# A change to a kernel

A Trainium2 kernel in Tile for eight cores. Each change is traced through the code before it is run; then its result is given, and at the end why.

## The inputs

From the reference program:

~~~python
D_MODEL = 1024
BATCH = 1
SEQ = 512
DEPTH = 4
N_MIXERS = 3
HEAD_DIM = 64
N_HEADS = D_MODEL // HEAD_DIM
Q_BLOCK = 128
NSA_KV_GROUPS = 4
NSA_CMP_LEN = 32
NSA_CMP_STRIDE = 16
NSA_CMP_HIDDEN = 256
NSA_SEL_LEN = 64
NSA_TOP_N = 16
NSA_WINDOW = 512
NSA_IN_DIM = N_HEADS * HEAD_DIM + 6 * NSA_KV_GROUPS * HEAD_DIM + 3 * N_HEADS
SB_IN_DIM = 3 * N_HEADS * HEAD_DIM
SWA_KV_HEADS = 2
SWA_WINDOW = 128
SWA_IN_DIM = (N_HEADS + 2 * SWA_KV_HEADS) * HEAD_DIM
D_FF = 2816
CONV_WIDTH = 3
RMS_EPS = 1e-6
NEG_INF = -1e30
SEL_FORCE = 1e4
N_NSA_LAYERS = (DEPTH + 2) // 3
N_SB_LAYERS = (DEPTH + 1) // 3
N_SWA_LAYERS = DEPTH // 3
kernel_name = "hybrid_nsa_stickbreak_swasink_convffn"
_drawn_inputs = setup_float32
def setup_float32(seed: int = 0) -> dict:
    key = jax.random.key(0)
    ks = jax.random.split(key, 20)
    f32 = jnp.float32
    hd = N_HEADS * HEAD_DIM
    def nrm(k, shape, fan_in):
        return jax.random.normal(k, shape, f32) * fan_in ** -0.5
    return {
        'x': jax.random.normal(ks[0], (BATCH, SEQ, D_MODEL), f32),
        'norm_g': 1.0 + 0.1 * jax.random.normal(ks[1], (DEPTH, 4, D_MODEL), f32),
        'nsa_w_in': nrm(ks[2], (N_NSA_LAYERS, D_MODEL, NSA_IN_DIM), D_MODEL),
        'nsa_cmp_pos': 0.1 * jax.random.normal(ks[3], (N_NSA_LAYERS, 2, NSA_CMP_LEN, HEAD_DIM), f32),
        'nsa_cmp_w1': nrm(ks[4], (N_NSA_LAYERS, 2, NSA_CMP_LEN * HEAD_DIM, NSA_CMP_HIDDEN), NSA_CMP_LEN * HEAD_DIM),
        'nsa_cmp_w2': nrm(ks[5], (N_NSA_LAYERS, 2, NSA_CMP_HIDDEN, HEAD_DIM), NSA_CMP_HIDDEN),
        'nsa_w_out': nrm(ks[6], (N_NSA_LAYERS, hd, D_MODEL), hd),
        'sb_w_in': nrm(ks[7], (N_SB_LAYERS, D_MODEL, SB_IN_DIM), D_MODEL),
        'sb_w_out': nrm(ks[8], (N_SB_LAYERS, hd, D_MODEL), hd),
        'swa_w_in': nrm(ks[9], (N_SWA_LAYERS, D_MODEL, SWA_IN_DIM), D_MODEL),
        'swa_sinks': 0.5 * jax.random.normal(ks[10], (N_SWA_LAYERS, N_HEADS), f32),
        'swa_w_out': nrm(ks[11], (N_SWA_LAYERS, hd, D_MODEL), hd),
        'ffn_w_up': nrm(ks[12], (DEPTH, D_MODEL, 2 * D_FF), D_MODEL),
        'ffn_conv_w': nrm(ks[13], (DEPTH, CONV_WIDTH, 2 * D_FF), CONV_WIDTH),
        'ffn_conv_b': 0.02 * jax.random.normal(ks[14], (DEPTH, 2 * D_FF), f32),
        'ffn_w_down': nrm(ks[15], (DEPTH, D_FF, D_MODEL), D_FF),
    }
def setup_float32(seed=0):
    import zlib
    import numpy as np
    out = dict(_drawn_inputs(seed))
    spreads = {}
    factors = {}
    for name, (base, spread) in spreads.items():
        noise = np.random.default_rng([zlib.crc32(name.encode()), seed]).standard_normal(out[name].shape)
        drawn = base * np.exp(spread * noise) if base else spread * noise
        out[name] = jnp.asarray(drawn.astype(out[name].dtype))
    for name, factor in factors.items():
        out[name] = (out[name] * factor).astype(out[name].dtype)
    return out
def setup_inputs():
    return {k: jnp.asarray(v).astype(jnp.bfloat16) for k, v in setup_float32(0).items()}
~~~

## The kernel

This version passes the check below.

~~~python
import ml_dtypes
import numpy as np
import concourse.bass as bass
from concourse import mybir
BF = mybir.dt.bfloat16
F32 = mybir.dt.float32
ACTF = mybir.ActivationFunctionType
OP = mybir.AluOpType
AX = mybir.AxisListType
RG = [list(range(8))]
NEG = -1.0e30
D, S, H, DH, FF = 1024, 512, 16, 64, 2816
FC = FF // 8
EPS = 1e-6
JP = [128, 128, 96]
def input_shard_spec():
    return {"x": (None, ("core_a", "core_b", "hbm"), None)}
def _host_tables():
    p = np.arange(128)
    x = np.arange(512)
    ident = np.eye(128, dtype=np.float32)
    pair = (p[:, None] % 64 == p[None, :] % 64).astype(np.float32)
    mdiag = np.where(p[None, :] >= p[:, None], 0.0, NEG)
    mstrict = np.where(p[None, :] > p[:, None], 0.0, NEG)
    mlow = np.where(p[None, :] < p[:, None], 0.0, NEG)
    ntri = np.where(p[:, None] >= p[None, :], -1.0, 0.0)
    n = np.arange(32)
    cmpm = np.where(x[None, :] >= 16 * n[:, None] + 31, 0.0, NEG)
    cmpm[31] = NEG
    cmpm = np.concatenate([cmpm, np.zeros((96, 512))], 0)
    bfc = np.concatenate([ident, mdiag, mstrict, mlow, ntri, cmpm], 1).astype(np.float32)
    f32c = pair.astype(np.float32)
    slopes = 2.0 ** (-8.0 * np.arange(1, 17) / 16)
    core = np.zeros((8, 128, 1600), np.float32)
    for c in range(8):
        for hh in range(2):
            s = slopes[2 * c + hh]
            b = np.where(x[None, :] - 384 <= p[:, None], s * (x[None, :] - 384.0), NEG)
            core[c, :, hh * 512:(hh + 1) * 512] = b
            y = np.arange(256)
            dist = 128 + p[:, None] - y[None, :]
            w = np.where((dist >= 0) & (dist < 128), s * (y[None, :] - 128.0), NEG)
            core[c, :, 1024 + hh * 256:1024 + (hh + 1) * 256] = w
            o = 1536 + hh * 16
            for j in range(4):
                core[c, :, o + j] = s * (128 * j + p)
                core[c, :, o + 4 + j] = -s * 128 * j
            core[c, :32, o + 8] = s * (16 * n + 31)
    t = np.arange(512).reshape(4, 128).T
    cb = np.zeros((8, 128, 2, 4, 32), np.float32)
    for c in range(8):
        for hh in range(2):
            s = slopes[2 * c + hh]
            cb[c, :, hh] = np.where(t[:, :, None] >= (16 * n + 31)[None, None, :], s * (16 * n + 31.0)[None, None, :], NEG)
    cb[..., 31] = NEG
    return bfc, f32c, core, cb.reshape(8, 128, 256)
def kernel(tc, ins, outs):
    nc = tc.nc
    out = outs[0]
    V, A, P, T, SP = nc.vector, nc.scalar, nc.gpsimd, nc.tensor, nc.sync
    from contextlib import ExitStack
    es = ExitStack()
    with es:
        const = es.enter_context(tc.sbuf_pool(name="const", bufs=1))
        wp = es.enter_context(tc.sbuf_pool(name="wp", bufs=1))
        st = es.enter_context(tc.sbuf_pool(name="st", bufs=1))
        land = es.enter_context(tc.sbuf_pool(name="land", bufs=1))
        psum = es.enter_context(tc.psum_pool(name="psum", bufs=8))
        def ps(shape=None, dt=F32):
            return psum.tile(shape or [128, 512], dt, name="ps", tag="ps")
        A.preload_act_table_set("natural_log_exp_and_others")
        pid = SP.partition_id()
        bfc_h, f32c_h, core_h, cb_h = _host_tables()
        t_bfc = nc.inline_tensor(bfc_h.astype(ml_dtypes.bfloat16), name="t_bfc")
        t_pair = nc.inline_tensor(f32c_h, name="t_pair")
        t_core = nc.inline_tensor(core_h, name="t_core")
        t_cb = nc.inline_tensor(cb_h, name="t_cb")
        xb = const.tile([128, 512], BF, name="xb")
        for hf in range(2):
            SP.dma_start(out=xb[hf * 64:(hf + 1) * 64, :], in_=ins["x"][0, :, hf * 512:(hf + 1) * 512])
        pair = const.tile([128, 128], F32, name="pair")
        SP.dma_start(out=pair[:], in_=t_pair[:, :])
        def load_g(l):
            g = wp.tile([128, 4, 512], BF, name="g", tag="g", bufs=2)
            for hf in range(2):
                src = ins["norm_g"][l, :, hf * 512:(hf + 1) * 512]
                SP.dma_start(out=g[hf * 64:(hf + 1) * 64, :, :], in_=src.unsqueeze(0).broadcast_to([64, 4, 512]))
            return g
        gts = {0: load_g(0)}
        bfc = const.tile([128, 1152], BF, name="bfc")
        SP.dma_start(out=bfc[:], in_=t_bfc[:, :])
        ident = bfc[:, 0:128]
        mdiag = bfc[:, 128:256]
        mstrict = bfc[:, 256:384]
        mlow = bfc[:, 384:512]
        ntri = bfc[:, 512:640]
        cmpm = bfc[:, 640:1152]
        nones = const.tile([128, 128], BF, name="nones")
        V.memset(nones[:], -1.0)
        def wslice(w, c0, n, nm, j=None):
            a = w[j, :, c0] if j is not None else w[:, c0]
            return a.rearrange("(k p) c -> p k c", p=128)
        def load_nsa_in(j):
            w = wp.tile([128, 8, 646], BF, name="w_in", tag="w_in", bufs=1)
            W = ins["nsa_w_in"]
            kv = [1024 + t * 256 + (pid // 2) * 64 for t in range(6)]
            def ld(dst0, src0, n):
                SP.dma_start(out=w[:, :, dst0:dst0 + n],
                             in_=W[j, :, bass.ds(src0, n)].rearrange("(k p) c -> p k c", p=128))
            ld(0, pid * 128, 128)
            ld(128, pid * 128 + 64, 64)
            ld(192, pid * 128, 64)
            ld(256, kv[2], 64)
            ld(320, kv[4], 64)
            ld(384, kv[0], 64)
            ld(448, kv[1], 64)
            ld(512, kv[3], 64)
            ld(576, kv[5], 64)
            ld(640, 2560 + pid * 6, 6)
            return w
        def load_nsa_cmp(j):
            w1 = wp.tile([128, 32, 256], BF, name="w1", tag="w1", bufs=1)
            for c in range(2):
                SP.dma_start(out=w1[c * 64:(c + 1) * 64, :, :],
                             in_=ins["nsa_cmp_w1"][j, c].rearrange("(l d) h -> d l h", d=64))
            w2 = wp.tile([128, 2, 2, 64], BF, name="w2", tag="w2", bufs=1)
            for c in range(2):
                SP.dma_start(out=w2[:, c, :, :], in_=ins["nsa_cmp_w2"][j, c].rearrange("(m p) d -> p m d", p=128))
            pos = wp.tile([32, 128], BF, name="pos", tag="pos", bufs=1)
            for c in range(2):
                SP.dma_start(out=pos[:, c * 64:(c + 1) * 64], in_=ins["nsa_cmp_pos"][j, c])
            return w1, w2, pos
        def load_sb_in():
            w = wp.tile([128, 8, 384], BF, name="w_in", tag="w_in", bufs=1)
            for t in range(3):
                SP.dma_start(out=w[:, :, t * 128:(t + 1) * 128],
                             in_=ins["sb_w_in"][0, :, bass.ds(t * 1024 + pid * 128, 128)].rearrange("(k p) c -> p k c", p=128))
            return w
        def load_swa_in():
            w = wp.tile([128, 8, 320], BF, name="w_in", tag="w_in", bufs=1)
            W = ins["swa_w_in"]
            kg = (pid // 4) * 64
            for d0, s0, n in [(0, pid * 128, 128), (128, 1024 + kg, 64), (192, 1024 + kg, 64), (256, 1152 + kg, 64)]:
                SP.dma_start(out=w[:, :, d0:d0 + n], in_=W[0, :, bass.ds(s0, n)].rearrange("(k p) c -> p k c", p=128))
            return w
        def load_wo(W, j):
            w = wp.tile([128, 8, 1024], BF, name="wo", tag="wo", bufs=1)
            SP.dma_start(out=w[:], in_=W[j].rearrange("(k p) c -> p k c", p=128))
            return w
        def load_up(l):
            w = wp.tile([128, 8, 2, FC], BF, name="wup", tag="wup", bufs=1)
            for gv in range(2):
                SP.dma_start(out=w[:, :, gv, :],
                             in_=ins["ffn_w_up"][l, :, bass.ds(gv * FF + pid * FC, FC)].rearrange("(k p) c -> p k c", p=128))
            return w
        def load_down(l):
            ws = []
            W = ins["ffn_w_down"][l].rearrange("(r q) c -> q r c", q=FC)
            for j in range(3):
                w = wp.tile([128, 8, 1024], BF, name="wd", tag="wd", bufs=3)
                n = JP[j]
                SP.dma_start(out=w[0:n, :, :], in_=W[j * 128:j * 128 + n])
                ws.append(w)
            return ws
        w_in0 = load_nsa_in(0)
        cmp0 = load_nsa_cmp(0)
        core = const.tile([128, 1600], F32, name="core")
        SP.dma_start(out=core[:], in_=t_core[bass.ds(pid, 1)].rearrange("o p f -> (o p) f"))
        cbt = const.tile([128, 2, 4, 32], F32, name="cbt")
        SP.dma_start(out=cbt[:].rearrange("p a b c -> p (a b c)"), in_=t_cb[bass.ds(pid, 1)].rearrange("o p f -> (o p) f"))
        bm = [core[:, hh * 512:(hh + 1) * 512] for hh in range(2)]
        bsw = [core[:, 1024 + hh * 256:1024 + (hh + 1) * 256] for hh in range(2)]
        col = [core[:, 1536 + hh * 16:1536 + (hh + 1) * 16] for hh in range(2)]
        wo0 = load_wo(ins["nsa_w_out"], 0)
        cp = const.tile([16, 2, FC], BF, name="cp")
        for gv in range(2):
            SP.dma_start(out=cp[0:12, gv, :], in_=ins["ffn_conv_w"][:, :, bass.ds(gv * FF + pid * FC, FC)].rearrange("l k c -> (l k) c"))
            SP.dma_start(out=cp[12:16, gv, :], in_=ins["ffn_conv_b"][:, bass.ds(gv * FF + pid * FC, FC)])
        snk = const.tile([128, 2], BF, name="snk")
        SP.dma_start(out=snk[:], in_=ins["swa_sinks"][0:1, bass.ds(pid * 2, 2)].broadcast_to([128, 2]))
        sink = const.tile([128, 2], F32, name="sink")
        V.tensor_copy(sink[:], snk[:])
        cpt = const.tile([128, 2, 3, 16], F32, name="cpt")
        for gv in range(2):
            for j in range(3):
                n = JP[j]
                pt = ps([128, 16], BF)
                T.transpose(pt[0:n, :], cp[:, gv, j * 128:j * 128 + n], ident[0:16, 0:16])
                V.tensor_copy(cpt[0:n, gv, j, :], pt[0:n, :])
        ag = [[land.tile([128, 8, 8, 64], BF, name=f"ag{k}")] for k in range(2)]
        aa = [land.tile([128, 8, 64], BF, name=f"aa{k}") for k in range(2)]
        fa = [[land.tile([128, 8, 64], BF, name=f"fa{k}_{j}") for j in range(3)] for k in range(2)]
        fin = ag[0][0][:].rearrange("p r k f -> p r (k f)")
        shared = [b[0][:] for b in ag] + [b[:] for b in aa] + [t[:] for b in fa for t in b]
        cc = es.enter_context(tc.collective(replica_groups=RG, shared_outs=shared, sems=40))
        semi = [0]
        def exchange(dst, src, **kw):
            s = cc.sems[semi[0]]
            semi[0] += 1
            inc = cc.remote_dma_broadcast_einops(dst, src, remote_sem=s, **kw)
            cc.wait_inc(s, inc, acquire=[dst])
        h = st.tile([128, 512], F32, name="h", tag="h", bufs=2)
        V.tensor_copy(h[:], xb[:])
        def small(shape, nm, dt=F32):
            return st.tile(shape, dt, name=nm, tag=nm, bufs=2)
        def sumsq(src):
            junk = st.tile([128, 512], BF, name="sqj", tag="sqj", bufs=1)
            ss = small([128, 1], "ss")
            A.activation(junk[:], src, ACTF.Square, accum_out=ss[:])
            return ss
        eps_t = const.tile([128, 1], F32, name="eps_t")
        V.memset(eps_t[:], EPS)
        nag = [0]
        def prenorm_gather(h, g_ap):
            ss = sumsq(h[:])
            hg = st.tile([128, 512], BF, name="hg", tag="hg", bufs=2)
            V.tensor_tensor(hg[:], h[:], g_ap, OP.mult)
            pr = ps([128, 64])
            T.matmul(pr[:], lhsT=ss[:].to_broadcast([128, 128]), rhs=pair[:, 0:64], start=True, stop=True)
            ln = small([128, 64], "ln64")
            A.activation(ln[:], pr[:], ACTF.Ln, bias=eps_t[:], scale=1.0 / D)
            rs = small([128, 64], "rs64")
            A.activation(rs[:], ln[:], ACTF.Exp, scale=-0.5)
            pt = ps([128, 4, 2, 64], BF)
            for c in range(4):
                T.transpose(pt[:, c, :, :].rearrange("p a b -> p (a b)"), hg[:, c * 128:(c + 1) * 128], ident)
            hs = st.tile([128, 8, 64], BF, name="hs", tag="hs", bufs=2)
            for hf in range(2):
                V.tensor_tensor(hs[:, hf * 4:(hf + 1) * 4, :], pt[:, :, hf, :],
                                rs[:].unsqueeze(1).broadcast_to([128, 4, 64]), OP.mult)
            buf = ag[nag[0] % 2][0]
            nag[0] += 1
            exchange(buf[:], hs[:], repeat="R p k f -> S p R k f")
            return buf
        def postnorm(u, h, g_ap):
            ss = sumsq(u[:])
            ug = st.tile([128, 512], F32, name="ug", tag="ug", bufs=1)
            V.tensor_tensor(ug[:], u[:], g_ap, OP.mult)
            pr = ps([128, 1])
            T.matmul(pr[:], lhsT=pair[:], rhs=ss[:], start=True, stop=True)
            ln = small([128, 1], "ln1")
            A.activation(ln[:], pr[:], ACTF.Ln, bias=eps_t[:], scale=1.0 / D)
            rs = small([128, 1], "rs1")
            A.activation(rs[:], ln[:], ACTF.Exp, scale=-0.5)
            hn = st.tile([128, 512], F32, name="h", tag="h", bufs=2)
            V.scalar_tensor_tensor(hn[:], ug[:], rs[:], h[:], OP.mult, OP.add)
            return hn
        def proj_cm(hb, w, c0, n, toks=True):
            o = ps()
            for k in range(8):
                T.matmul(o[0:n, :], lhsT=w[:, k, c0:c0 + n], rhs=hb[:, :, k, :], start=(k == 0), stop=(k == 7))
            return o
        def proj_tm(hb, w, c0, n, i):
            o = ps()
            for k in range(8):
                for r in range(2):
                    T.matmul(o[r * 64:(r + 1) * 64, 0:n], lhsT=hb[:, 2 * i + r, k, :], rhs=w[:, k, c0:c0 + n],
                             start=(k == 0), stop=(k == 7))
            return o
        def act_tile(nm, shape, dt=BF, bufs=1):
            return st.tile(shape, dt, name=nm, tag=nm, bufs=bufs)
        def max_cols(Sps, bias, m):
            junk = st.tile([128, 512], BF, name="mxj", tag="mxj", bufs=2)
            n = Sps.shape[-1]
            V.tensor_tensor_reduce(junk[:, 0:n], Sps, bias, 1.0, -1.0e29, OP.add, OP.max, m)
        def out_proj(oT, wo, cnt):
            dst = aa[cnt % 2]
            exchange(dst[:], oT[:], rearrange="R p (S f) -> S p R f", sizes={"f": 64})
            u = ps()
            for r in range(8):
                for hf in range(2):
                    T.matmul(u[hf * 64:(hf + 1) * 64, :], lhsT=dst[:, r, :], rhs=wo[:, r, hf * 512:(hf + 1) * 512],
                             start=(r == 0), stop=(r == 7))
            return u
        def softmax_T(q, kT, vaug, j_keys, negm, sb, tag, mask, O, nb):
            pass
        def nsa(hb, w, cmpw, wo, cnt):
            w1, w2, pos = cmpw
            qT = act_tile("qT", [128, 512])
            qsT = act_tile("qsT", [128, 512])
            kT = act_tile("kT", [128, 512])
            cT = act_tile("cT", [128, 512])
            pc = proj_cm(hb, w, 384, 128)
            V.tensor_copy(cT[:], pc[:])
            pq = proj_cm(hb, w, 0, 128)
            A.mul(qT[:], pq[:], 0.125)
            pk = proj_cm(hb, w, 256, 128)
            A.copy(kT[:], pk[:])
            pqs = proj_cm(hb, w, 128, 128)
            A.mul(qsT[:], pqs[:], 0.125)
            vS = act_tile("vS", [128, 4, 65])
            vW = act_tile("vW", [128, 4, 65])
            V.memset(vS[:, :, 64:65], 1.0)
            V.memset(vW[:, :, 64:65], 1.0)
            gt = act_tile("gt", [128, 4, 6], F32)
            for i in range(4):
                pv = proj_tm(hb, w, 512, 134, i)
                V.tensor_copy(vS[:, i, 0:64], pv[:, 0:64])
                V.tensor_copy(vW[:, i, 0:64], pv[:, 64:128])
                A.activation(gt[:, i, :], pv[:, 128:134], ACTF.Exp, scale=-1.0)
            V.tensor_scalar(gt[:], gt[:], 1.0, None, OP.add)
            V.reciprocal(gt[:], gt[:])
            posT = act_tile("posT", [128, 32], BF)
            pp = ps([128, 32], BF)
            T.transpose(pp[:], pos[:], ident[0:32, 0:32])
            V.tensor_copy(posT[:], pp[:])
            flat = act_tile("flat", [128, 32, 31])
            for lo in range(2):
                win = cT[:, 0:496].rearrange("p (n l) -> p l n", l=16) if lo == 0 else cT[:, 16:512].rearrange("p (n l) -> p l n", l=16)
                V.tensor_tensor(flat[:, lo * 16:(lo + 1) * 16, :], win,
                                posT[:, lo * 16:(lo + 1) * 16].unsqueeze(2).broadcast_to([128, 16, 31]), OP.add)
            hid_ps = [ps([128, 2, 32]) for _ in range(2)]
            for m in range(2):
                for l in range(32):
                    for c in range(2):
                        T.matmul(hid_ps[c][:, m, 0:31], lhsT=w1[c * 64:(c + 1) * 64, l, m * 128:(m + 1) * 128],
                                 rhs=flat[c * 64:(c + 1) * 64, l, :], start=(l == 0), stop=(l == 31))
            hid = act_tile("hid", [128, 2, 2, 32])
            he = act_tile("he", [128, 2, 2, 32], F32)
            for c in range(2):
                A.activation(he[:, c, :, 0:31], hid_ps[c][:, :, 0:31], ACTF.Exp, scale=-1.0)
                V.tensor_scalar(he[:, c, :, 0:31], he[:, c, :, 0:31], 1.0, None, OP.add)
                V.reciprocal(he[:, c, :, 0:31], he[:, c, :, 0:31])
                V.tensor_tensor(hid[:, c, :, 0:31], hid_ps[c][:, :, 0:31], he[:, c, :, 0:31], OP.mult)
            pck = ps([64, 32])
            pcv = ps([32, 64])
            for m in range(2):
                T.matmul(pck[:, 0:31], lhsT=w2[:, 0, m, :], rhs=hid[:, 0, m, 0:31], start=(m == 0), stop=(m == 1))
            for m in range(2):
                T.matmul(pcv[0:31, :], lhsT=hid[:, 1, m, 0:31], rhs=w2[:, 1, m, :], start=(m == 0), stop=(m == 1))
            ckT = act_tile("ckT", [64, 32])
            V.tensor_copy(ckT[:, 0:31], pck[:, 0:31])
            cv = act_tile("cv", [32, 65])
            V.memset(cv[:, 64:65], 1.0)
            V.tensor_copy(cv[0:31, 0:64], pcv[0:31, :])
            qsrc = {(0, 1): qT[0:64], (1, 1): qsT[0:64], (0, 2): qsT[64:128], (1, 2): qT[64:128],
                    (0, 0): qT[0:64], (1, 0): qsT[0:64]}
            ksrc = {1: kT[0:64], 2: kT[64:128]}
            PT = {}
            for hh in range(2):
                for b in (1, 2):
                    q, k = qsrc[hh, b], ksrc[b]
                    m = small([128, 4], "m4")
                    for i in range(4):
                        sp_ = ps()
                        n = (i + 1) * 128
                        T.matmul(sp_[:, 0:n], lhsT=q[:, i * 128:(i + 1) * 128], rhs=k[:, 0:n], start=True, stop=True)
                        max_cols(sp_[:, 0:n], bm[hh][:, 512 - n:512], m[:, i:i + 1])
                    nm = small([128, 4], "nm4", BF)
                    V.scalar_tensor_tensor(nm[:], m[:], -1.0, col[hh][:, 4:8], OP.mult, OP.add)
                    pts = []
                    for j in range(4):
                        tp = ps()
                        n = 512 - 128 * j
                        T.matmul(tp[:, 0:n], lhsT=k[:, j * 128:(j + 1) * 128], rhs=q[:, j * 128:512], start=True, stop=False)
                        T.matmul(tp[:, 0:128], lhsT=ident, rhs=mdiag, start=False, stop=False)
                        for i in range(j, 4):
                            T.matmul(tp[:, (i - j) * 128:(i - j + 1) * 128], lhsT=nm[:, i:i + 1].to_broadcast([128, 128]),
                                     rhs=ident, start=False, stop=(i == 3))
                        pt = st.tile([128, n], BF, name=f"pt{j}", tag=f"pt{j}", bufs=4)
                        A.activation(pt[:], tp[:, 0:n], ACTF.Exp, bias=col[hh][:, j:j + 1])
                        pts.append(pt)
                    PT[hh, b] = pts
            for hh in range(2):
                q = qsrc[hh, 0]
                m = small([128, 4], "m4")
                sp_ = ps([128, 4, 32])
                for i in range(4):
                    T.matmul(sp_[:, i, 0:31], lhsT=q[:, i * 128:(i + 1) * 128], rhs=ckT[:, 0:31], start=True, stop=True)
                for i in range(4):
                    max_cols(sp_[:, i, 0:31], cbt[:, hh, i, 0:31], m[:, i:i + 1])
                nm = small([128, 4], "nm4", BF)
                V.tensor_scalar(nm[:], m[:], -1.0, None, OP.mult)
                tp = ps()
                T.matmul(tp[0:31, :], lhsT=ckT[:, 0:31], rhs=q, start=True, stop=False)
                T.matmul(tp[0:31, :], lhsT=ident[0:31, 0:31], rhs=cmpm[0:31, :], start=False, stop=False)
                for i in range(4):
                    T.matmul(tp[0:31, i * 128:(i + 1) * 128], lhsT=nm[:, i:i + 1].to_broadcast([128, 31]), rhs=ident,
                             start=False, stop=(i == 3))
                pt = st.tile([32, 512], BF, name="ptc", tag="ptc", bufs=2)
                A.activation(pt[0:31, :], tp[0:31, :], ACTF.Exp, bias=col[hh][0:31, 8:9])
                PT[hh, 0] = pt
            oT = act_tile("oT", [128, 512])
            po = ps()
            for i in range(4):
                O = ps([128, 6, 65])
                for hh in range(2):
                    T.matmul(O[:, hh * 3, :], lhsT=PT[hh, 0][0:31, i * 128:(i + 1) * 128], rhs=cv[0:31, :], start=True, stop=True)
                    for b, v in ((1, vS), (2, vW)):
                        for j in range(i + 1):
                            T.matmul(O[:, hh * 3 + b, :], lhsT=PT[hh, b][j][:, (i - j) * 128:(i - j + 1) * 128],
                                     rhs=v[:, j, :], start=(j == 0), stop=(j == i))
                cf = small([128, 6], "cf")
                V.tensor_scalar(cf[:], O[:, :, 64], 1e-30, None, OP.max)
                V.reciprocal(cf[:], cf[:])
                V.tensor_tensor(cf[:], cf[:], gt[:, i, :], OP.mult)
                on = st.tile([128, 3, 2, 64], BF, name="on", tag="on", bufs=2)
                V.tensor_tensor(on[:].rearrange("p b h d -> p h b d"), O[:, :, 0:64].rearrange("p (h b) d -> p h b d", h=2),
                                cf[:].rearrange("p (h b) -> p h b", h=2).unsqueeze(3).broadcast_to([128, 2, 3, 64]), OP.mult)
                for b in range(3):
                    T.matmul(po[:, i * 128:(i + 1) * 128], lhsT=on[:, b, :, :].rearrange("p h d -> p (h d)"), rhs=ident,
                             start=(b == 0), stop=(b == 2))
            V.tensor_copy(oT[:], po[:])
            return out_proj(oT, wo, cnt)
        def sb(hb, w, wo, cnt):
            qT = act_tile("qT", [128, 512])
            kT = act_tile("kT", [128, 512])
            pq = proj_cm(hb, w, 0, 128)
            A.mul(qT[:], pq[:], 0.125)
            pk = proj_cm(hb, w, 128, 128)
            V.tensor_copy(kT[:], pk[:])
            v = act_tile("v", [128, 4, 128])
            for i in range(4):
                pv = proj_tm(hb, w, 256, 128, i)
                V.tensor_copy(v[:, i, :], pv[:, 0:128])
            zs, sps = {}, {}
            for hh in range(2):
                q, k = qT[hh * 64:(hh + 1) * 64], kT[hh * 64:(hh + 1) * 64]
                big = [ps(), ps(), ps()]
                zt = [big[0][:, :], big[1][:, 0:384], big[2][:, 0:256], big[1][:, 384:512]]
                for j in range(4):
                    n = 512 - 128 * j
                    T.matmul(zt[j], lhsT=k[:, j * 128:(j + 1) * 128], rhs=q[:, j * 128:512], start=(j < 3), stop=True, skip_group_check=True)
                    T.matmul(zt[j][:, 0:128], lhsT=ident, rhs=mstrict, start=False, stop=True, skip_group_check=True)
                zs[hh] = zt
            for hh in range(2):
                for j in range(4):
                    n = 512 - 128 * j
                    s_ = st.tile([128, n], BF, name=f"pt{j}", tag=f"pt{j}", bufs=4)
                    A.activation(s_[:], zs[hh][j], ACTF.Softplus)
                    sps[hh, j] = s_
            aT = {}
            for hh in range(2):
                for j in (3, 2, 1, 0):
                    n = 512 - 128 * j
                    zt = zs[hh][j]
                    for jj in range(3, j, -1):
                        T.matmul(zt[:, (jj - j) * 128:], lhsT=nones[:], rhs=sps[hh, jj][:], start=False, stop=True, skip_group_check=True)
                    T.matmul(zt, lhsT=ntri, rhs=sps[hh, j][:], start=False, stop=True, skip_group_check=True)
            for hh in range(2):
                for j in (3, 2, 1, 0):
                    n = 512 - 128 * j
                    a_ = st.tile([128, n], BF, name=f"at{j}", tag=f"at{j}", bufs=2)
                    A.activation(a_[:], zs[hh][j], ACTF.Exp)
                    aT[hh, j] = a_
            po = ps()
            for hh in range(2):
                for j in range(4):
                    T.matmul(po[hh * 64:(hh + 1) * 64, j * 128:512], lhsT=v[:, j, hh * 64:(hh + 1) * 64], rhs=aT[hh, j][:],
                             start=(j == 0), stop=(j == 3))
            oT = act_tile("oT", [128, 512])
            V.tensor_copy(oT[:], po[:])
            return out_proj(oT, wo, cnt)
        def swa(hb, w, wo, cnt):
            qT = act_tile("qT", [128, 512])
            kT = act_tile("kT", [128, 512])
            pq = proj_cm(hb, w, 0, 128)
            A.mul(qT[:], pq[:], 0.125)
            pk = proj_cm(hb, w, 128, 128)
            V.tensor_copy(kT[:], pk[:])
            v = act_tile("vS", [128, 4, 65])
            V.memset(v[:, :, 64:65], 1.0)
            for i in range(4):
                pv = proj_tm(hb, w, 256, 64, i)
                V.tensor_copy(v[:, i, 0:64], pv[:, 0:64])
            PT, sk = {}, {}
            for hh in range(2):
                q, k = qT[hh * 64:(hh + 1) * 64], kT[hh * 64:(hh + 1) * 64]
                m = small([128, 4], "m4")
                for i in range(4):
                    sp_ = ps()
                    x0 = 128 if i == 0 else 0
                    T.matmul(sp_[:, x0:256], lhsT=q[:, i * 128:(i + 1) * 128], rhs=k[:, (i - 1) * 128 + x0:(i + 1) * 128], start=True, stop=True)
                    max_cols(sp_[:, x0:256], bsw[hh][:, x0:256], m[:, i:i + 1])
                skt = small([128, 4], "skt")
                V.tensor_scalar(skt[:], col[hh][:, 0:4], sink[:, hh:hh + 1], None, OP.add)
                ma = small([128, 4], "ma4")
                V.tensor_tensor(ma[:], m[:], col[hh][:, 4:8], OP.subtract)
                V.tensor_tensor(ma[:], ma[:], skt[:], OP.max)
                nm = small([128, 4], "nm4", BF)
                V.tensor_scalar(nm[:], ma[:], -1.0, None, OP.mult)
                V.tensor_tensor(skt[:], skt[:], nm[:], OP.add)
                es_ = small([128, 4], "esk")
                A.activation(es_[:], skt[:], ACTF.Exp)
                sk[hh] = es_
                pts = []
                for j in range(4):
                    tp = ps()
                    n = 256 if j < 3 else 128
                    T.matmul(tp[:, 0:n], lhsT=k[:, j * 128:(j + 1) * 128], rhs=q[:, j * 128:j * 128 + n], start=True, stop=False)
                    T.matmul(tp[:, 0:128], lhsT=ident, rhs=mdiag, start=False, stop=False)
                    if j < 3:
                        T.matmul(tp[:, 128:256], lhsT=ident, rhs=mlow, start=False, stop=False)
                    for i in range(j, min(j + 2, 4)):
                        T.matmul(tp[:, (i - j) * 128:(i - j + 1) * 128], lhsT=nm[:, i:i + 1].to_broadcast([128, 128]),
                                 rhs=ident, start=False, stop=(i == min(j + 1, 3)))
                    pt = st.tile([128, 256], BF, name=f"pw{j}", tag=f"at{j}", bufs=2)
                    A.activation(pt[:, 0:n], tp[:, 0:n], ACTF.Exp, bias=col[hh][:, j:j + 1])
                    pts.append(pt)
                PT[hh] = pts
            oT = act_tile("oT", [128, 512])
            po = ps()
            for i in range(4):
                O = ps([128, 2, 65])
                for hh in range(2):
                    js = [i - 1, i] if i else [0]
                    for j in js:
                        T.matmul(O[:, hh, :], lhsT=PT[hh][j][:, (i - j) * 128:(i - j + 1) * 128], rhs=v[:, j, :],
                                 start=(j == js[0]), stop=(j == i))
                cf = small([128, 2], "cf2")
                for hh in range(2):
                    V.tensor_tensor(cf[:, hh:hh + 1], O[:, hh, 64:65], sk[hh][:, i:i + 1], OP.add)
                V.reciprocal(cf[:], cf[:])
                on = st.tile([128, 2, 64], BF, name="on2", tag="on2", bufs=2)
                V.tensor_tensor(on[:], O[:, :, 0:64], cf[:].unsqueeze(2).broadcast_to([128, 2, 64]), OP.mult)
                T.matmul(po[:, i * 128:(i + 1) * 128], lhsT=on[:].rearrange("p h d -> p (h d)"), rhs=ident, start=True, stop=True)
            V.tensor_copy(oT[:], po[:])
            return out_proj(oT, wo, cnt)
        def ffn(hb, l, wup, wd):
            dsts = fa[l % 2]
            for j in range(3):
                n = JP[j]
                ys = []
                for gv in (1, 0):
                    o = ps()
                    for k in range(8):
                        T.matmul(o[0:n, :], lhsT=wup[:, k, gv, j * 128:j * 128 + n], rhs=hb[:, :, k, :], start=(k == 0), stop=(k == 7))
                    y = st.tile([128, 512], F32, name="y", tag="y", bufs=4)
                    c = lambda t: cpt[0:n, gv, j, t:t + 1]
                    A.activation(y[0:n, :], o[0:n, :], ACTF.Identity, bias=c(12 + l), scale=c(3 * l + 2))
                    V.scalar_tensor_tensor(y[0:n, 1:], o[0:n, 0:511], c(3 * l + 1), y[0:n, 1:], OP.mult, OP.add)
                    V.scalar_tensor_tensor(y[0:n, 2:], o[0:n, 0:510], c(3 * l), y[0:n, 2:], OP.mult, OP.add)
                    ys.append(y)
                sg = st.tile([128, 512], F32, name="sg", tag="sg", bufs=2)
                A.activation(sg[0:n, :], ys[1][0:n, :], ACTF.Silu)
                gT = st.tile([128, 512], BF, name="gT", tag="gT", bufs=2)
                V.tensor_tensor(gT[0:n, :], sg[0:n, :], ys[0][0:n, :], OP.mult)
                exchange(dsts[j][0:n], gT[0:n, :], rearrange="R p (S f) -> S p R f", sizes={"f": 64})
            u = ps()
            for j in range(3):
                n = JP[j]
                for r in range(8):
                    for hf in range(2):
                        T.matmul(u[hf * 64:(hf + 1) * 64, :], lhsT=dsts[j][0:n, r, :], rhs=wd[j][0:n, r, hf * 512:(hf + 1) * 512],
                                 start=(j == 0 and r == 0), stop=(j == 2 and r == 7))
            return u
        w_cur = (w_in0, cmp0, wo0)
        for l in range(4):
            g = gts[l]
            hb = prenorm_gather(h, g[:, 0, :])
            wup = load_up(l)
            wd = load_down(l)
            w_in, cmpw, wo = w_cur
            if l in (0, 3):
                u = nsa(hb, w_in, cmpw, wo, l)
            elif l == 1:
                u = sb(hb, w_in, wo, l)
            else:
                u = swa(hb, w_in, wo, l)
            h = postnorm(u, h, g[:, 1, :])
            hb = prenorm_gather(h, g[:, 2, :])
            if l < 3:
                gts[l + 1] = load_g(l + 1)
                if l == 0:
                    w_cur = (load_sb_in(), None, load_wo(ins["sb_w_out"], 0))
                elif l == 1:
                    w_cur = (load_swa_in(), None, load_wo(ins["swa_w_out"], 0))
                else:
                    w_cur = (load_nsa_in(1), load_nsa_cmp(1), load_wo(ins["nsa_w_out"], 1))
            u = ffn(hb, l, wup, wd)
            h = postnorm(u, h, g[:, 3, :])
        hf16 = st.tile([128, 512], BF, name="hf16", tag="hg", bufs=2)
        V.tensor_copy(hf16[:], h[:])
        exchange(fin, hf16[:], repeat="R p f -> S p R f")
        for hf in range(2):
            SP.dma_start(out=out[0, :, hf * 512:(hf + 1) * 512].rearrange("(r p) f -> p r f", p=64),
                         in_=fin[hf * 64:(hf + 1) * 64, :, :])
~~~

## The check

Each version is built for the chip and then run in the instruction-level simulator with its race detector on. The run must end, and the outputs must be finite and agree with the reference within bounds. A version can fail by a data race, a semaphore race, a deadlock, NaN or inf, wrong values, a read of memory that it has not written, or a refusal by the build. The simulator fills memory that was never written with NaN and refuses most reads of bytes that still belong to an earlier tile. Tile gives a tile its slot at its first write; tiles of one tag take their slots in the order in which the code first writes them, while other ready work may be reordered; a deadlock over slots is found when the kernel is built.

## Change 1, to the kernel above

~~~diff
--- before.py
+++ after.py
@@ -101,22 +101,20 @@
             a = w[j, :, c0] if j is not None else w[:, c0]
             return a.rearrange("(k p) c -> p k c", p=128)
         def load_nsa_in(j):
-            w = wp.tile([128, 8, 646], BF, name="w_in", tag="w_in", bufs=1)
+            w = wp.tile([128, 8, 518], BF, name="w_in", tag="w_in", bufs=1)
             W = ins["nsa_w_in"]
             kv = [1024 + t * 256 + (pid // 2) * 64 for t in range(6)]
             def ld(dst0, src0, n):
                 SP.dma_start(out=w[:, :, dst0:dst0 + n],
                              in_=W[j, :, bass.ds(src0, n)].rearrange("(k p) c -> p k c", p=128))
+            ld(256, kv[0], 64)
+            ld(320, kv[1], 64)
             ld(0, pid * 128, 128)
-            ld(128, pid * 128 + 64, 64)
-            ld(192, pid * 128, 64)
-            ld(256, kv[2], 64)
-            ld(320, kv[4], 64)
-            ld(384, kv[0], 64)
-            ld(448, kv[1], 64)
-            ld(512, kv[3], 64)
-            ld(576, kv[5], 64)
-            ld(640, 2560 + pid * 6, 6)
+            ld(128, kv[2], 64)
+            ld(192, kv[4], 64)
+            ld(384, kv[3], 64)
+            ld(448, kv[5], 64)
+            ld(512, 2560 + pid * 6, 6)
             return w
         def load_nsa_cmp(j):
             w1 = wp.tile([128, 32, 256], BF, name="w1", tag="w1", bufs=1)
@@ -137,10 +135,10 @@
                              in_=ins["sb_w_in"][0, :, bass.ds(t * 1024 + pid * 128, 128)].rearrange("(k p) c -> p k c", p=128))
             return w
         def load_swa_in():
-            w = wp.tile([128, 8, 320], BF, name="w_in", tag="w_in", bufs=1)
+            w = wp.tile([128, 8, 256], BF, name="w_in", tag="w_in", bufs=1)
             W = ins["swa_w_in"]
             kg = (pid // 4) * 64
-            for d0, s0, n in [(0, pid * 128, 128), (128, 1024 + kg, 64), (192, 1024 + kg, 64), (256, 1152 + kg, 64)]:
+            for d0, s0, n in [(0, pid * 128, 128), (128, 1024 + kg, 64), (192, 1152 + kg, 64)]:
                 SP.dma_start(out=w[:, :, d0:d0 + n], in_=W[0, :, bass.ds(s0, n)].rearrange("(k p) c -> p k c", p=128))
             return w
         def load_wo(W, j):
@@ -153,17 +151,59 @@
                 SP.dma_start(out=w[:, :, gv, :],
                              in_=ins["ffn_w_up"][l, :, bass.ds(gv * FF + pid * FC, FC)].rearrange("(k p) c -> p k c", p=128))
             return w
-        def load_down(l):
-            ws = []
+        def load_down(l, j):
             W = ins["ffn_w_down"][l].rearrange("(r q) c -> q r c", q=FC)
-            for j in range(3):
-                w = wp.tile([128, 8, 1024], BF, name="wd", tag="wd", bufs=3)
-                n = JP[j]
-                SP.dma_start(out=w[0:n, :, :], in_=W[j * 128:j * 128 + n])
-                ws.append(w)
-            return ws
-        w_in0 = load_nsa_in(0)
-        cmp0 = load_nsa_cmp(0)
+            w = wp.tile([128, 8, 1024], BF, name=f"wd{j}", tag=f"wd{j}", bufs=1)
+            n = JP[j]
+            SP.dma_start(out=w[0:n, :, :], in_=W[j * 128:j * 128 + n])
+            return w
+        WT = {}
+        gates_n = [0]
+        def gate(src, chain):
+            gates_n[0] += 1
+            t = const.tile([1, 8], BF, name=f"gate{gates_n[0]}")
+            SP.dma_start(out=t[0:1, 0:2], in_=src)
+            if chain:
+                SP.dma_start(out=t[0:1, 4:6], in_=t[0:1, 0:2])
+        mix_in = [lambda: load_nsa_in(0), load_sb_in, load_swa_in, lambda: load_nsa_in(1)]
+        mix_out = [("nsa_w_out", 0), ("sb_w_out", 0), ("swa_w_out", 0), ("nsa_w_out", 1)]
+        def fetch(what, l):
+            if what == "in":
+                WT["in", l] = mix_in[l]()
+            elif what == "cmp":
+                WT["cmp", l] = load_nsa_cmp(0 if l == 0 else 1)
+            elif what == "wo":
+                WT["wo", l] = load_wo(ins[mix_out[l][0]], mix_out[l][1])
+            elif what == "up":
+                WT["up", l] = load_up(l)
+            elif what == "g":
+                gts[l] = load_g(l)
+            else:
+                WT[what, l] = load_down(l, what)
+        plan = {
+            ("M", 0): [("cmp", 0), ("wo", 0), ("up", 0), (0, 0)],
+            ("X", 0): [(1, 0)],
+            ("F", 0): [(2, 0), ("g", 1), ("in", 1)],
+            ("Y", 0): [("wo", 1)],
+            ("M", 1): [("up", 1), (0, 1)],
+            ("X", 1): [(1, 1)],
+            ("F", 1): [(2, 1), ("g", 2), ("in", 2)],
+            ("Y", 1): [("wo", 2)],
+            ("M", 2): [("up", 2), (0, 2)],
+            ("X", 2): [(1, 2)],
+            ("F", 2): [(2, 2), ("g", 3), ("in", 3)],
+            ("Y", 2): [("cmp", 3)],
+            ("M", 3): [("wo", 3), ("up", 3), (0, 3), (1, 3)],
+            ("X", 3): [(2, 3)],
+            ("F", 3): [],
+            ("Y", 3): [],
+        }
+        def run_plan(seg, l, src):
+            if plan[seg, l]:
+                gate(src, seg in "XY")
+                for what, ll in plan[seg, l]:
+                    fetch(what, ll)
+        fetch("in", 0)
         core = const.tile([128, 1600], F32, name="core")
         SP.dma_start(out=core[:], in_=t_core[bass.ds(pid, 1)].rearrange("o p f -> (o p) f"))
         cbt = const.tile([128, 2, 4, 32], F32, name="cbt")
@@ -171,7 +211,6 @@
         bm = [core[:, hh * 512:(hh + 1) * 512] for hh in range(2)]
         bsw = [core[:, 1024 + hh * 256:1024 + (hh + 1) * 256] for hh in range(2)]
         col = [core[:, 1536 + hh * 16:1536 + (hh + 1) * 16] for hh in range(2)]
-        wo0 = load_wo(ins["nsa_w_out"], 0)
         cp = const.tile([16, 2, FC], BF, name="cp")
         for gv in range(2):
             SP.dma_start(out=cp[0:12, gv, :], in_=ins["ffn_conv_w"][:, :, bass.ds(gv * FF + pid * FC, FC)].rearrange("l k c -> (l k) c"))
@@ -187,11 +226,11 @@
                 pt = ps([128, 16], BF)
                 T.transpose(pt[0:n, :], cp[:, gv, j * 128:j * 128 + n], ident[0:16, 0:16])
                 V.tensor_copy(cpt[0:n, gv, j, :], pt[0:n, :])
-        ag = [[land.tile([128, 8, 8, 64], BF, name=f"ag{k}")] for k in range(2)]
+        ag = [land.tile([128, 8, 8, 64], BF, name=f"ag{k}") for k in range(2)]
         aa = [land.tile([128, 8, 64], BF, name=f"aa{k}") for k in range(2)]
         fa = [[land.tile([128, 8, 64], BF, name=f"fa{k}_{j}") for j in range(3)] for k in range(2)]
-        fin = ag[0][0][:].rearrange("p r k f -> p r (k f)")
-        shared = [b[0][:] for b in ag] + [b[:] for b in aa] + [t[:] for b in fa for t in b]
+        fin = ag[0][:].rearrange("p r k f -> p r (k f)")
+        shared = [b[:] for b in ag] + [b[:] for b in aa] + [t[:] for b in fa for t in b]
         cc = es.enter_context(tc.collective(replica_groups=RG, shared_outs=shared, sems=40))
         semi = [0]
         def exchange(dst, src, **kw):
@@ -228,7 +267,7 @@
             for hf in range(2):
                 V.tensor_tensor(hs[:, hf * 4:(hf + 1) * 4, :], pt[:, :, hf, :],
                                 rs[:].unsqueeze(1).broadcast_to([128, 4, 64]), OP.mult)
-            buf = ag[nag[0] % 2][0]
+            buf = ag[nag[0] % 2]
             nag[0] += 1
             exchange(buf[:], hs[:], repeat="R p k f -> S p R k f")
             return buf
@@ -250,6 +289,12 @@
             for k in range(8):
                 T.matmul(o[0:n, :], lhsT=w[:, k, c0:c0 + n], rhs=hb[:, :, k, :], start=(k == 0), stop=(k == 7))
             return o
+        def proj_pair(hb, w, c0, c1):
+            o = ps()
+            for k in range(8):
+                for t, c in ((0, c0), (1, c1)):
+                    T.matmul(o[t * 64:(t + 1) * 64, :], lhsT=w[:, k, c:c + 64], rhs=hb[:, :, k, :], start=(k == 0), stop=(k == 7))
+            return o
         def proj_tm(hb, w, c0, n, i):
             o = ps()
             for k in range(8):
@@ -266,6 +311,8 @@
         def out_proj(oT, wo, cnt):
             dst = aa[cnt % 2]
             exchange(dst[:], oT[:], rearrange="R p (S f) -> S p R f", sizes={"f": 64})
+            run_plan("X", cnt, oT[0:1, 0:2])
+            wo = WT["wo", cnt]
             u = ps()
             for r in range(8):
                 for hf in range(2):
@@ -275,18 +322,18 @@
         def softmax_T(q, kT, vaug, j_keys, negm, sb, tag, mask, O, nb):
             pass
         def nsa(hb, w, cmpw, wo, cnt):
-            w1, w2, pos = cmpw
             qT = act_tile("qT", [128, 512])
             qsT = act_tile("qsT", [128, 512])
             kT = act_tile("kT", [128, 512])
             cT = act_tile("cT", [128, 512])
-            pc = proj_cm(hb, w, 384, 128)
+            pc = proj_cm(hb, w, 256, 128)
             V.tensor_copy(cT[:], pc[:])
+            run_plan("M", cnt, cT[0:1, 0:2])
             pq = proj_cm(hb, w, 0, 128)
             A.mul(qT[:], pq[:], 0.125)
-            pk = proj_cm(hb, w, 256, 128)
+            pk = proj_cm(hb, w, 128, 128)
             A.copy(kT[:], pk[:])
-            pqs = proj_cm(hb, w, 128, 128)
+            pqs = proj_pair(hb, w, 64, 0)
             A.mul(qsT[:], pqs[:], 0.125)
             vS = act_tile("vS", [128, 4, 65])
             vW = act_tile("vW", [128, 4, 65])
@@ -294,12 +341,13 @@
             V.memset(vW[:, :, 64:65], 1.0)
             gt = act_tile("gt", [128, 4, 6], F32)
             for i in range(4):
-                pv = proj_tm(hb, w, 512, 134, i)
+                pv = proj_tm(hb, w, 384, 134, i)
                 V.tensor_copy(vS[:, i, 0:64], pv[:, 0:64])
                 V.tensor_copy(vW[:, i, 0:64], pv[:, 64:128])
                 A.activation(gt[:, i, :], pv[:, 128:134], ACTF.Exp, scale=-1.0)
             V.tensor_scalar(gt[:], gt[:], 1.0, None, OP.add)
             V.reciprocal(gt[:], gt[:])
+            w1, w2, pos = WT["cmp", cnt]
             posT = act_tile("posT", [128, 32], BF)
             pp = ps([128, 32], BF)
             T.transpose(pp[:], pos[:], ident[0:32, 0:32])
@@ -407,6 +455,7 @@
             kT = act_tile("kT", [128, 512])
             pq = proj_cm(hb, w, 0, 128)
             A.mul(qT[:], pq[:], 0.125)
+            run_plan("M", cnt, qT[0:1, 0:2])
             pk = proj_cm(hb, w, 128, 128)
             V.tensor_copy(kT[:], pk[:])
             v = act_tile("v", [128, 4, 128])
@@ -429,6 +478,7 @@
                     s_ = st.tile([128, n], BF, name=f"pt{j}", tag=f"pt{j}", bufs=4)
                     A.activation(s_[:], zs[hh][j], ACTF.Softplus)
                     sps[hh, j] = s_
+            A.preload_act_table_set("natural_log_exp_and_others")
             aT = {}
             for hh in range(2):
                 for j in (3, 2, 1, 0):
@@ -456,12 +506,13 @@
             kT = act_tile("kT", [128, 512])
             pq = proj_cm(hb, w, 0, 128)
             A.mul(qT[:], pq[:], 0.125)
-            pk = proj_cm(hb, w, 128, 128)
+            run_plan("M", cnt, qT[0:1, 0:2])
+            pk = proj_pair(hb, w, 128, 128)
             V.tensor_copy(kT[:], pk[:])
             v = act_tile("vS", [128, 4, 65])
             V.memset(v[:, :, 64:65], 1.0)
             for i in range(4):
-                pv = proj_tm(hb, w, 256, 64, i)
+                pv = proj_tm(hb, w, 192, 64, i)
                 V.tensor_copy(v[:, i, 0:64], pv[:, 0:64])
             PT, sk = {}, {}
             for hh in range(2):
@@ -529,6 +580,8 @@
                     c = lambda t: cpt[0:n, gv, j, t:t + 1]
                     A.activation(y[0:n, :], o[0:n, :], ACTF.Identity, bias=c(12 + l), scale=c(3 * l + 2))
                     V.scalar_tensor_tensor(y[0:n, 1:], o[0:n, 0:511], c(3 * l + 1), y[0:n, 1:], OP.mult, OP.add)
+                    if j == 0 and gv == 1:
+                        run_plan("F", l, y[0:1, 0:1].bitcast(BF))
                     V.scalar_tensor_tensor(y[0:n, 2:], o[0:n, 0:510], c(3 * l), y[0:n, 2:], OP.mult, OP.add)
                     ys.append(y)
                 sg = st.tile([128, 512], F32, name="sg", tag="sg", bufs=2)
@@ -536,6 +589,9 @@
                 gT = st.tile([128, 512], BF, name="gT", tag="gT", bufs=2)
                 V.tensor_tensor(gT[0:n, :], sg[0:n, :], ys[0][0:n, :], OP.mult)
                 exchange(dsts[j][0:n], gT[0:n, :], rearrange="R p (S f) -> S p R f", sizes={"f": 64})
+            A.preload_act_table_set("natural_log_exp_and_others")
+            run_plan("Y", l, gT[0:1, 0:2])
+            wd = [WT[j, l] for j in range(3)]
             u = ps()
             for j in range(3):
                 n = JP[j]
@@ -544,30 +600,21 @@
                         T.matmul(u[hf * 64:(hf + 1) * 64, :], lhsT=dsts[j][0:n, r, :], rhs=wd[j][0:n, r, hf * 512:(hf + 1) * 512],
                                  start=(j == 0 and r == 0), stop=(j == 2 and r == 7))
             return u
-        w_cur = (w_in0, cmp0, wo0)
         for l in range(4):
             g = gts[l]
             hb = prenorm_gather(h, g[:, 0, :])
-            wup = load_up(l)
-            wd = load_down(l)
-            w_in, cmpw, wo = w_cur
+            if l == 1:
+                A.preload_act_table_set("softplus")
             if l in (0, 3):
-                u = nsa(hb, w_in, cmpw, wo, l)
+                u = nsa(hb, WT["in", l], None, None, l)
             elif l == 1:
-                u = sb(hb, w_in, wo, l)
+                u = sb(hb, WT["in", l], None, l)
             else:
-                u = swa(hb, w_in, wo, l)
+                u = swa(hb, WT["in", l], None, l)
             h = postnorm(u, h, g[:, 1, :])
             hb = prenorm_gather(h, g[:, 2, :])
-            if l < 3:
-                gts[l + 1] = load_g(l + 1)
-                if l == 0:
-                    w_cur = (load_sb_in(), None, load_wo(ins["sb_w_out"], 0))
-                elif l == 1:
-                    w_cur = (load_swa_in(), None, load_wo(ins["swa_w_out"], 0))
-                else:
-                    w_cur = (load_nsa_in(1), load_nsa_cmp(1), load_wo(ins["nsa_w_out"], 1))
-            u = ffn(hb, l, wup, wd)
+            A.preload_act_table_set("silu_and_others")
+            u = ffn(hb, l, WT["up", l], None)
             h = postnorm(u, h, g[:, 3, :])
         hf16 = st.tile([128, 512], BF, name="hf16", tag="hg", bufs=2)
         V.tensor_copy(hf16[:], h[:])
~~~

### Trace

1. The diff, in order.
 - `load_nsa_in`: `w_in` narrows 646 to 518 columns and is repacked.
 - `load_swa_in`: 320 to 256 columns; the duplicate key load goes.
 - `load_down(l, j)`: one tile per call, tags `wd0`..`wd2`, bufs=1 each.
 - New `WT`, `gate`, `fetch`, `plan`, `run_plan`; early `cmp0` and `wo0` loads go.
 - `ag` loses a list level; `fin`, `shared` and `buf` follow.
 - New `proj_pair`: one `ps` bank.
 - `out_proj`, `nsa`, `sb`, `swa` and `ffn` call `run_plan`; weights come from `WT`.
 - Activation table preloads are added: `"softplus"`, `"silu_and_others"`, `"natural_log_exp_and_others"`.
 - The main loop loses `w_cur`, `load_up`, `load_down` and `load_g`.

2. NSA columns. Written: 0–127 q, 128–191 kv[2], 192–255 kv[4], 256–319 kv[0], 320–383 kv[1], 384–447 kv[3], 448–511 kv[5], 512–517 gates. The ten old loads become eight and 512+6 = 518 fills the tile. Reads: `proj_cm(hb, w, 256, 128)` gives kv[0], kv[1], as old 384 did; `proj_cm(hb, w, 128, 128)` gives kv[2], kv[4], as old 256 did; `proj_tm(hb, w, 384, 134, i)` covers 384–517, with gates at `pv[:, 128:134]`. All columns are written and the meanings match.

3. `proj_pair(hb, w, 64, 0)`: rows 0–63 use columns 64–127 (head 1), rows 64–127 columns 0–63 (head 0). The old columns 128–255 held `pid*128+64` and then `pid*128`, the same swap. Do the two open groups clear each other in one bank? Group t=0 writes partitions 0–63, quadrants 0 and 1; t=1 writes 64–127, quadrants 2 and 3. The Trainium skill (PSUM page) limits the clear by a starting matmul to the bank times the quadrants written and calls groups in different quadrants independent. At k=0 both start, at k=1..6 both add, at k=7 both stop. Sums stay intact. M=64 at output partitions 0 and 64 is a legal column position.

4. SWA: q 0–127, k 128–191, v 192–255. `proj_pair(hb, w, 128, 128)` writes the same key head to both halves, which the old duplicate loads did. `proj_tm(hb, w, 192, 64, i)` reads exactly v. Width 256 is covered.

5. Is every `WT` key traced before its read?
 - Layer 0: `fetch("in", 0)` early; M0 in `nsa` gives cmp, wo, up, wd0, and `w1, w2, pos = WT["cmp", cnt]` stands after it. X0 gives wd1, F0 wd2, all before `wd = [WT[j, l] for j in range(3)]`.
 - Layer 1: in and g from F0, wo from Y0, up and wd0 from M1, wd1 from X1, wd2 from F1. `gts[1]` is read at the loop top after F0.
 - Layer 2 repeats layer 1.
 - Layer 3: in and g from F2, cmp from Y2, wo, up, wd0, wd1 from M3, wd2 from X3.
 `WT["up", l]` is evaluated at the `ffn` call, after M. Integer `what` falls to the `else`. No key is missing; wd2 fills 96 partitions and only `0:n` is read.

6. Slot cycles with bufs=1 and an in-order SP stream of gates and loads. `("in", 1)` at F0 needs `w_in` 0, last read in `nsa` 0, already traced. `("wo", 1)` at Y0 needs `wo` 0, read in `out_proj` 0. `("up", 1)`, `(0, 1)` at M1, `(1, 1)` at X1 and `(2, 1)` at F1 need readers inside `ffn` 0, traced earlier. `("cmp", 3)` needs readers in `nsa` 0. At M3 `wo` 2 was read in `out_proj` 2 and wd0, wd1 in `ffn` 2. For `g`, bufs=2: at F0 g 1 takes the second slot; at F1 g 2 needs g 0, whose last use is the postnorm of layer 0; at F2 g 3 needs g 1. Can a gate hold SP ahead of a load its own source needs? M0's source `cT` needs only `hb` and `w_in` 0; X's `oT` at layer 0 needs cmp, issued at M0; F's `y` needs `up`, issued at M; Y's `gT` needs no wd. Each gate's source depends only on loads traced before it, so that order has no cycle.

7. Gate operands. `cT[0:1, 0:2]`, `qT`, `oT` and `gT` are SBUF bf16, 4 bytes into `t[0:1, 0:2]`. `y[0:1, 0:1].bitcast(BF)` is one fp32 as two bf16, also 4 bytes, no cast. All sit in SBUF, so no DMA touches PSUM. The chain DMA reads `t[0:1, 0:2]` and writes `t[0:1, 4:6]`, disjoint; the Trainium skill (DMA page) says two DMAs on one queue are not ordered and the second must wait on the first's semaphore. Both name the same tile, so Tile tracks the read after write and emits that wait.

8. F's gate stands between two vector updates of `y`. It reads column 0, written by the Identity activation; the updates write columns 1.. and 2... Tile also tracks this read, and the slot of `y` waits for it. At X, gate and exchange both only read `oT`; its next writer waits for both. At Y, `gT` is the j=2 tile, written on partition 0. No unordered pair.

9. Gate tiles: 13 plans are non-empty besides Y3, F3 and none other: M 4, X 4, F 3, Y 3, so 14 tiles, correcting the 13. At 32 bytes each this is 448 bytes, while `w_in` falls from 10336 to 8288 bytes and the wd total stays 3×16384. Space shrinks.

10. Remote buffers. Exchange count: 4×(1+1+1+3)+1 = 25 of 40 semaphores, unchanged. Reuse of `ag`, `aa`, `fa` keeps its parity; the `proj_pair` read of `hb` feeds `qsT` or `kT`, hence `oT`, so a core still sends its mixer output only after its reads.

11. Table preloads. Could a wrong set be active for Ln, Exp or Copy? The kernel above ran Softplus and Silu with only the first preload, so loads are put in where a function needs another set; a preload moves a load, not a value. Whether `"softplus"` and `"silu_and_others"` are accepted names is not in the lines; the Trainium skill does not say. That stays open.

12. The riskiest new access is the slot chain of the bufs=1 weight tags behind gates on SP, closed by each fetch standing after its predecessor's last read. No fault follows from the printed lines; the residue is the set names. The forecast is a pass.

Verdict before the run: it passes the check (chance of passing: 82 in 100).

### Result

The version passed the check.

## Why change 1 passed

A near version failed with a data race:

~~~text
concourse.bass_interp.WorkerRaceCondition: Worker process crashed during simulation: 2 (exit code 1), 3 (exit code 1), 4 (exit code 1), 5 (exit code 1), 6 (exit code 1), 7 (exit code 1), 8 (exit code 1)
Worker 2 raised bass_rust.RaceCondition: Multi-core race on ag0_165: prior op issued by core 1, current op issued by core 0 (detected on core 1)
WRITE(ag0_165) without proper synchronization with prior op READ(ag0_165) that updates DMAHW4_88 to 64, but this WRITE only waited on DMAHW4_88 >= 48. The prior op is SDMA packets on HWDGE queue of SP (qSPDynamicHW) engines 0 (#28 on engine 0).
[cut]
~~~

From that version to this one (the hunks that bear on the fault; 4 others are left out):

~~~diff
--- before.py
+++ after.py
@@ -310,5 +312,5 @@
             dst = aa[cnt % 2]
             exchange(dst[:], oT[:], rearrange="R p (S f) -> S p R f", sizes={"f": 64})
-            run_plan("X", cnt, dst[0:1, 0, 0:1])
+            run_plan("X", cnt, oT[0:1, 0:2])
             wo = WT["wo", cnt]
             u = ps()
@@ -328,4 +329,5 @@
             pc = proj_cm(hb, w, 256, 128)
             V.tensor_copy(cT[:], pc[:])
+            run_plan("M", cnt, cT[0:1, 0:2])
             pq = proj_cm(hb, w, 0, 128)
             A.mul(qT[:], pq[:], 0.125)
@@ -453,4 +456,5 @@
             pq = proj_cm(hb, w, 0, 128)
             A.mul(qT[:], pq[:], 0.125)
+            run_plan("M", cnt, qT[0:1, 0:2])
             pk = proj_cm(hb, w, 128, 128)
             V.tensor_copy(kT[:], pk[:])
@@ -503,4 +507,5 @@
             pq = proj_cm(hb, w, 0, 128)
             A.mul(qT[:], pq[:], 0.125)
+            run_plan("M", cnt, qT[0:1, 0:2])
             pk = proj_pair(hb, w, 128, 128)
             V.tensor_copy(kT[:], pk[:])
@@ -576,4 +581,6 @@
                     A.activation(y[0:n, :], o[0:n, :], ACTF.Identity, bias=c(12 + l), scale=c(3 * l + 2))
                     V.scalar_tensor_tensor(y[0:n, 1:], o[0:n, 0:511], c(3 * l + 1), y[0:n, 1:], OP.mult, OP.add)
+                    if j == 0 and gv == 1:
+                        run_plan("F", l, y[0:1, 0:1].bitcast(BF))
                     V.scalar_tensor_tensor(y[0:n, 2:], o[0:n, 0:510], c(3 * l), y[0:n, 2:], OP.mult, OP.add)
                     ys.append(y)
@@ -584,5 +591,5 @@
                 exchange(dsts[j][0:n], gT[0:n, :], rearrange="R p (S f) -> S p R f", sizes={"f": 64})
             A.preload_act_table_set("natural_log_exp_and_others")
-            run_plan("Y", l, dsts[2][0:1, 0, 0:1])
+            run_plan("Y", l, gT[0:1, 0:2])
             wd = [WT[j, l] for j in range(3)]
             u = ps()
@@ -599,7 +606,6 @@
             if l == 1:
                 A.preload_act_table_set("softplus")
-            run_plan("M", l, hb[0:1, 0, 0, 0:1])
             if l in (0, 3):
-                u = nsa(hb, WT["in", l], WT["cmp", l], None, l)
+                u = nsa(hb, WT["in", l], None, None, l)
             elif l == 1:
                 u = sb(hb, WT["in", l], None, l)
@@ -609,5 +615,4 @@
             hb = prenorm_gather(h, g[:, 2, :])
             A.preload_act_table_set("silu_and_others")
-            run_plan("F", l, hb[0:1, 0, 0, 0:1])
             u = ffn(hb, l, WT["up", l], None)
             h = postnorm(u, h, g[:, 3, :])
~~~

The change could most easily have broken at its new gate reads. An M or F gate is an SP DMA that copies a few bytes into a tile that nothing reads again, so no later send depends on what it wrote. In the near version `run_plan("M", l, hb[0:1, 0, 0, 0:1])` read the gathered buffer. The message reports a WRITE of `ag0_165` issued by core 0 against a READ on core 1 by an SP DMA: the read raises `DMAHW4_88` to 64, the write had waited only for 48. The message does not name the line. Of the gates printed, only an M gate reads `ag0`: mixer gathers land in `ag0` and FFN gathers in `ag1`, and the X and Y gates read `aa` and `fa`.

The rule follows from the message and from what `cc.wait_inc` does: it holds no engine, and this core's later accesses of `dst` wait for the count. With no handshake between the cores in between, a peer's next push is ordered behind a read only if that read reaches something this core sends first.

Here every gate reads a local tile: `cT[0:1, 0:2]`, `qT[0:1, 0:2]`, `oT[0:1, 0:2]`, `y[0:1, 0:1].bitcast(BF)`, `gT[0:1, 0:2]`. No peer writes those, and Tile makes the next local writer wait. Until the output DMA, the landing buffers are read only by matmuls. Their results feed `oT`, `gT` or `h`, which must be sent before a peer can refill the buffer.

On a chip. No chip run of this version is shown, and a pass in the simulator leaves that open.

The trace in hindsight. The forecast was right. Step 10 came nearest: it follows the reads of `hb` through `oT` to the next send. Its stated case is `proj_pair`, and it does not ask whether the gates read `ag`, `aa` or `fa`. Step 7 lists the gate sources without drawing that point, step 8 orders them only against local writers, and step 12 ranks the slot chain as the main risk, so the decisive point was reached only in part.

Step 9's "13 plans are non-empty" is false: 4 + 4 + 3 + 3 = 14, which the step itself then corrects. The 448 bytes hold, as do 25 exchanges and 10336 against 8288 bytes.

The pass settles step 11's doubt for the build and simulator: the set names are accepted.

To carry over. When a change adds a DMA read of a buffer that peers write remotely, check that the read's completion reaches something this core sends before the peers' next push; local tile tracking does not cover remote writers.
